# A change to a kernel

A Trainium2 kernel in raw Bass. Each change is traced through the code before it is run; then its result is given, and at the end why.

## The inputs

From the reference program:

~~~python
D_MODEL = 1024
BATCH = 1
SEQ = 512
DEPTH = 1
MEM_LEN = 256
RET_HEADS = 4
RET_HEAD_DIM = 128
RET_WIDTH = RET_HEADS * RET_HEAD_DIM
DIFF_HEADS = 4
DIFF_HALF_DIM = 64
DIFF_V_DIM = 2 * DIFF_HALF_DIM
DIFF_WIDTH = DIFF_HEADS * DIFF_V_DIM
MIX_WIDTH = RET_WIDTH + DIFF_WIDTH
IN_COLS = 4 * RET_WIDTH + 3 * DIFF_WIDTH
MEM_HEADS = 4
MEM_HEAD_DIM = D_MODEL // MEM_HEADS
D_FF = 2816
CHUNK = 128
Q_BLOCK = 128
EPS = 1e-6
NEG_BIG = -1e30
NEG_INF = -1e30
BIG = 1e30
NSA_HEADS = 16
NSA_GROUPS = 4
NSA_HPG = NSA_HEADS // NSA_GROUPS
NSA_DH = 64
NSA_SCALE = NSA_DH ** -0.5
CMP_BLOCK = 32
CMP_STRIDE = 16
CMP_HIDDEN = 128
SEL_BLOCK = 64
SEL_TOPK = 16
N_LOCAL_FORCED = 2
WINDOW = 512
SEL_QBLOCK = 32
WIN_QBLOCK = 128
ML_HEADS = 4
ML_DH = 128
ML_CHUNK = 64
CONV_WIDTH = 4
MEM_DH = 128
MEM_SCALE = MEM_DH ** -0.5
D_FF_2 = -(-8 * D_MODEL // (3 * 256)) * 256
N_BRANCH = 3
NSA_Q = NSA_HEADS * NSA_DH
NSA_KV = NSA_GROUPS * NSA_DH
ML_W = ML_HEADS * ML_DH
def setup_inputs(seed=0):
    out = dict(first_inputs(seed))
    for name, value in second_inputs(seed + 1).items():
        if name != "x":
            out[name + "_2"] = value
    return out
def setup_inputs(seed=0):
    import zlib
    import numpy as np
    out = dict(_drawn_inputs(seed))
    spreads = {}
    factors = {'norm_ffn1': 3.304,
     'ret_norm': 5.545,
     'diff_q_norm': 4.184,
     'diff_k_norm': 4.155,
     'diff_norm': 3.497,
     'norm_mem_q': 8.0,
     'norm_mem_kv': 8.0,
     'mem_q_norm': 8.0,
     'mem_k_norm': 8.0,
     'norm_ffn2': 6.054,
     'cmp_pe_k_2': 64.0,
     'ml_conv_b_2': 28.545,
     'g_mem_2': 5.377,
     'cmp_w1_k_2': 5.018,
     'cmp_w2_k_2': 5.064,
     'cmp_pe_v_2': 8.0,
     'ml_head_g_2': 8.0}
    for name, (base, spread) in spreads.items():
        noise = np.random.default_rng([zlib.crc32(name.encode()), seed]).standard_normal(out[name].shape)
        drawn = base * np.exp(spread * noise) if base else spread * noise
        out[name] = __import__('jax').numpy.asarray(drawn.astype(out[name].dtype))
    for name, factor in factors.items():
        out[name] = (out[name] * factor).astype(out[name].dtype)
    return out
~~~

## The kernel

This version passes the check below. Parts that the changes do not touch are left out, as marked.

~~~python
from contextlib import ExitStack, contextmanager
import numpy as np
import concourse.bass as bass
from concourse import mybir
F32 = mybir.dt.float32
F32R = mybir.dt.float32r
ACT = mybir.ActivationFunctionType
ALU = mybir.AluOpType
AX = mybir.AxisListType
P = 128
D = 1024
T = 512
M = 256
KD = D // P
TT = T // P
MT = M // P
FF = 2816
KF = FF // P
# ... lines 19 to 26 left out
RING = 4
CHUNKS = (4, 7, 4, 7)
EARLY = ((6, (0, 1)), (4, (2, 3)), (1, ()))
G_FFN1, G_MIX, G_MEMQ, G_MEMKV, G_FFN2, G_OUT, G_PRE2, G_MEM2, G_POST2, G_PREF2, G_POSTF2 = range(0, 88, 8)
# ... lines 31 to 37 left out
NPAR = C_PE + CMP_L
# ... lines 39 to 42 left out
K_CUM = 1024
K_CADD = 1536
# ... lines 45 to 55 stand in the diff
                longer=len(LONGER), **{f"free{b}": 1 for b in range(8)})
OUT_X = dict(products=8, splits=8, highs=8, hhis=KD, hlos=KD, xs=8, squares=8, sums=8)
OUT_Z = dict(products=8, splits=8, highs=8, hhis=KD, hlos=KD, free0=4, free1=4, squares=KD, sums=KD - 1)
ADD_Z = dict(stats=1, free3=1, rcp=1, roots=1, spreads=1, dve=KD, xs=KD, squares=KD, taken=KD - 1)
# ... lines 60 to 69 left out
MEMA = dict(products=16, splits=16, highs=16, free0=4, free1=4, free2=4, free4=4, free5=4, free6=8, free7=4, stats=4,
            spreads=4, sqs=4, rcp=4, rinv=4, normed=4, scores=8, negmax=8, dve=20, probs=8, turned=8, outs=8, hhis=KD,
            hlos=KD, plows=3, xs=8, squares=KD, sums=KD - 1, cleared=1)
# ... lines 73 to 108 left out
        self.base = {**{f"free{b}": 1 for b in range(8)}, "cats": 1, "xs": 1}
        self.turn, self.events = None, {}
    def at(self, name, more=0):
        value = self.base.get(name, 0) + more
        if self.turn is not None and self.events.get(name, 0):
            value = self.turn * self.events[name] + value
        return value
    def past(self, events, turns=1):
        for name, k in events.items():
            self.base[name] = self.base.get(name, 0) + k * turns
        for slot, k in slot_loads(events):
            self.base[f"loads{slot}"] = self.base.get(f"loads{slot}", 0) + k * turns
    @contextmanager
    def turns(self, engine, turns, events):
        with engine.Fori(0, turns) as i:
            self.turn = i
            self.events = {**events, **{f"loads{s}": k for s, k in slot_loads(events)}}
            yield i
        self.turn, self.events = None, {}
        self.past(events, turns)
def build(nc, xT, memT, mem2T, par, con, tab, headtab, w8, w7, w4, gatew, cmpw1, cmpw2, outT):
    with ExitStack() as ctx:
# ... lines 131 to 134 left out
        def sem(name):
            return ctx.enter_context(nc.semaphore(name))
        bank = [ctx.enter_context(nc.psum_tensor(f"bank{b}", [P, 512], F32)) for b in range(8)]
        x = sb("x", KD, T)
        hhi, hlo = sbr("hhi", KD, T), sbr("hlo", KD, T)
# ... lines 140 to 143 left out
        hid, hid_r = twofold("hid", KF, T)
# ... lines 145 to 148 left out
        slot = [sb(f"slot{s}", KD, P) for s in range(RING)]
        slot += [hid[:, t:t + 2, :].rearrange("p a (b c) -> p (a b) c", c=P) for t in (16, 20)]
        parts = [sbr(f"parts{s}", 2, KD, P) for s in range(2)]
        params = sb("params", NPAR)
# ... lines 153 to 158 left out
        rinv = sb("rinv", T)
        silu = sb("silu", 3, T)
# ... lines 161 to 165 left out
        ex = sb("ex", 3, T)
# ... lines 167 to 202 left out
        exm = (ex[:, 0, :], ex[:, 1, :], ex[:, 2, :], hid[:, 20, :])
        decay = hid[:, 18, :]
# ... lines 205 to 210 stand in the diff
        cat_low = [hid_r[:, k, :] for k in range(16)]
# ... lines 212 to 214 left out
        ms, root_ms = hp[:, 0:8], hp[:, 8:16]
# ... lines 216 to 234 left out
        params_loaded = sem("params_loaded")
# ... lines 236 to 244 left out
        free = [sem(f"bank{b}_free") for b in range(8)]
        products = sem("panel_products")
        stats = sem("sums_over_partitions")
# ... lines 248 to 251 left out
        rcp = sem("reciprocal_mean_square")
        spreads = sem("inverse_rms_spread")
        roots = sem("column_roots")
        meant = sem("column_means")
        taken = sem("squares_summed_by_columns")
# ... lines 257 to 260 left out
        hlos = sem("h_low_parts")
        xs = sem("x_tiles")
# ... lines 263 to 274 left out
        squares = sem("squares")
        sqs = sem("head_squares")
        hhis = sem("h_high_parts")
# ... lines 278 to 282 left out
        highs = sem("panel_high_parts")
# ... lines 284 to 289 stand in the diff
        zeros_set = sem("zeros_set")
        block = ctx.enter_context(nc.Block())
        @block.sync
        def _(sp):
# ... lines 294 to 297 left out
            for phase, (turns, events, ktiles) in enumerate(STREAM):
                c = slots_used(len(ktiles))
                per = {k: ktiles.count(k) for k in set(ktiles)}
                first = 0
# ... lines 302 to 414 left out
        def _(pool):
# ... lines 416 to 430 left out
            def split(nth, j, product=None, kt=KD, load=1, halves=False):
                if product != "act":
                    pool.wait_ge(loaded[j], 16 * n.at(f"loads{j}", load))
                    pool.wait_ge(products, n.at("products", product))
                w, (high, low) = slot[j][:, 0:kt, :], (parts[nth % 2][:, c, 0:kt, :] for c in range(2))
                if product != "act":
                    pool.tensor_tensor(high, w, nought.unsqueeze(2).to_broadcast([P, KD, P]), ALU.add).then_inc(highs, 1)
                pool.wait_ge(highs, n.at("highs", nth + 1))
                if halves:
                    pool.tensor_tensor(low[:, 0:4, :], w[:, 0:4, :], high[:, 0:4, :].bitcast(F32),
                                       ALU.subtract).then_inc(longer, 1)
                    w, high, low = w[:, 4:kt, :], high[:, 4:kt, :], low[:, 4:kt, :]
                pool.tensor_tensor(low, w, high.bitcast(F32), ALU.subtract).then_inc(splits, 1)
            def split_turns(turns, events, panels, last=None, between=None):
                with n.turns(pool, turns, events) as i:
                    for nth, j in enumerate(panels):
                        split(nth, j, "act" if last is None else last[nth] if nth < 2 else panels[nth - 2] + 1)
                        if nth == 1 and between is not None:
                            between(i)
            def cleared_before_turns():
# ... lines 451 to 458 stand in the diff
                    if q == 2:
                        cleared_before_turns()
                    split(q, q % RING, "act", CHUNKS[q // KD], halves=q in LONGER)
                    if q >= DOWN - 6:
                        add_square(q - DOWN + 6, q % 2)
                add_square(6, 0)
                n.past(FFN_DOWN)
            def out_product(events):
                cleared_before_turns()
                for q in range(KD):
                    split(q, q % RING, "act")
                    if q >= 2:
                        add_square(q - 2, q % 2)
# ... lines 472 to 478 stand in the diff
            for p in range(30):
                split(p, p % RING, "act" if 10 <= p < 28 else -KV1["products"] if p < 2 else p - 1, load=1 + p // RING)
            for a, k in enumerate(LATE[3:]):
                pool.wait_ge(hhis, n.at("hhis", LATE.index(k) + 1))
                pool.tensor_tensor(hlo[:, k, :], hid[:, k, :], hhi[:, k, :].bitcast(F32), ALU.subtract).then_inc(plows, 1)
# ... lines 484 to 490 left out
            n.past(NORM)
            for p in range(10):
# ... lines 493 to 508 stand in the diff
            pool.memset(ssum[:, :], 0.0).then_inc(zeros_set, 1)
# ... lines 510 to 524 left out
            with n.turns(pool, KD, MERGE):
                for q in range(6):
                    kt = (8, 8, 8, 4, 8, 4)[q]
                    high, low = (merge_parts[q][:, c, 0:kt, :] for c in range(2))
# ... lines 529 to 536 stand in the diff
            n = Counts()
            def panel(j, out, moving, stationary_tokens=False, k0=0, ks_=KD, start=True, stop=True, load=1):
                pe.wait_ge(loaded[j], 16 * n.at(f"loads{j}", load))
# ... lines 540 to 549 left out
            def h_panel(nth, out, stationary_tokens=False, ready=None, between=None, moving=(hhi, hlo),
                        kt=KD, start=True, stop=True, halves=None):
                high, low = (parts[nth % 2][:, c, :, :] for c in range(2))
                mhi, mlo = moving
# ... lines 554 to 581 left out
            def emptied(b, more=0):
                pe.wait_ge(free[b], n.at(f"free{b}", more))
# ... lines 584 to 593 left out
            def norm_columns(summed=None):
                if summed is None:
                    pe.wait_ge(sums, n.at("sums"))
                else:
                    pe.wait_ge(gsums, summed)
                emptied(3)
                for t in range(TT):
                    pe.matmul(bank[3][:, t:t + 1], ssum[:, t * P:(t + 1) * P], ones[:, 0:1], start=(t == 0), stop=False,
                              skip_group_check=True)
                pe.wait_ge(squares, n.at("squares"))
                for t in range(TT):
                    mm = pe.matmul(bank[3][:, t:t + 1], sq[:, 1, t * P:(t + 1) * P], ones[:, 0:1], start=False,
                                   stop=(t == TT - 1), skip_group_check=True)
                mm.then_inc(stats, 1)
            def tile_columns(k, freed=0):
                if k == 0:
                    emptied(3, freed)
                pe.wait_ge(squares, n.at("squares", k + 1))
                for t in range(TT):
                    mm = pe.matmul(bank[3][:, t:t + 1], sq[:, k % 2, t * P:(t + 1) * P], ones[:, 0:1],
                                   start=(k == 0 and t == 0), stop=(k == KD - 1 and t == TT - 1), skip_group_check=True)
                mm.then_inc(taken if k < KD - 1 else stats, 1)
# ... lines 616 to 620 left out
            def norm_of_tiles(events):
                for k in range(KD):
                    tile_columns(k, events.get("free3", 0))
                n.past(events)
                norm_spread()
            def norm_spread():
                pe.wait_ge(roots, n.at("roots", 1))
                for t in range(TT):
                    mm = pe.transpose(bank[3][:, t * P:(t + 1) * P], root_ms[:, t:t + 1].to_broadcast([P, P]), ident)
                mm.then_inc(spreads, 1)
# ... lines 631 to 642 stand in the diff
                    memory_norm()
                    n.past(MEM_NORM)
                for c, k in enumerate(CHUNKS):
                    for m in range(KD):
                        if c == 0:
                            emptied(m)
                        h_panel(c * KD + m, bank[m][:, :], ready=None if m else n.at("hlos", sum(CHUNKS[:c + 1])),
                                moving=stores[c % 2], kt=k, start=(c == 0), stop=(c == len(CHUNKS) - 1),
                                halves=LONGER.index(c * KD + m) if c * KD + m in LONGER else None)
                n.past(FFN_DOWN)
# ... lines 653 to 674 left out
            def causal_out(out, values, start=True):
                for j in range(TT):
                    mm = pe.matmul(out[:, j * P:T], values(j), PT[:, j, j * P:T], start=(start and j == 0),
                                   stop=(start and j == TT - 1), skip_group_check=not start)
# ... lines 679 to 688 stand in the diff
                if p == 0:
# ... lines 690 to 933 left out
            h_done = n.at("hlos")
            def query(p, a, b):
                out, (high, low) = bank[p % 2][:, :], (parts[p % 2][:, c, :, :] for c in range(2))
                if a == 0:
                    pe.wait_ge(splits, n.at("splits", p + 1))
                    if p >= 10:
# ... lines 940 to 952 stand in the diff
            def query_sums(h):
# ... lines 954 to 959 left out
                mm.then_inc(stats, 1)
# ... lines 961 to 985 left out
            def finished(p, a, b, low_parts=False):
                out, (high, low) = bank[p % 2][:, :], (parts[p % 2][:, c, :, :] for c in range(2))
                if a == 0 and not low_parts:
                    pe.wait_ge(splits, n.at("splits", p + 1))
                    emptied(p % 2, p // 2)
                for k in range(a, b):
                    if low_parts:
                        if k < 3:
# ... lines 994 to 1013 stand in the diff
            query(0, 0, 24)
# ... lines 1015 to 1050 left out
            last_pair(8)
            last_pair(9)
# ... lines 1053 to 1061 stand in the diff
                    if h == 0:
                        pe.wait_ge(mems, n.at("mems"))
# ... lines 1064 to 1455 left out
            with n.turns(pe, KD, MERGE):
                for q in range(6):
# ... lines 1458 to 1462 left out
                    else:
                        k0, kt = ((0, 8), (8, 4), (12, 4))[j]
                        moving = list(zip(cat_high, cat_low))[k0:k0 + kt]
                        pe.wait_ge(hlos, cat_lows + k0 + kt)
                    for k, (mhi, mlo) in enumerate(moving):
                        pe.matmul(bank[q % 2][:, :], high[:, k, :], mhi, start=(k == 0), stop=False)
                        pe.matmul(bank[q % 2][:, :], low[:, k, :], mhi, start=False, stop=False)
                    for k, (mhi, mlo) in enumerate(moving):
                        mm = pe.matmul(bank[q % 2][:, :], high[:, k, :], mlo, start=False, stop=(k == len(moving) - 1))
# ... lines 1472 to 1480 stand in the diff
        def _(act):
            n = Counts()
            act.dma_start(params[:, :], par).then_inc(params_loaded, 16)
# ... lines 1484 to 1490 left out
            def square(k, parity, source):
                if k >= 2 or n.base.get("sums", 0):
                    act.wait_ge(sums, n.at("sums", k - 1))
                act.activation(sq[:, parity, 0:source.shape[1]], source, ACT.Square).then_inc(squares, 1)
# ... lines 1495 to 1502 left out
            def root_table():
                at = roots_ready[0]
                act.activation(warm[:, at:at + 1], ones[:, 0:1], ACT.Sqrt)
                roots_ready[0] += 1
# ... lines 1507 to 1515 left out
            def copy(out, source, b, scale=1.0):
                act.activation(out, source, ACT.Copy, scale=scale).then_inc(free[b], 1)
            def high_part(nth, j, product, load=1, kt=KD):
                act.wait_ge(loaded[j], 16 * n.at(f"loads{j}", load))
                if product is not None:
                    act.wait_ge(products, n.at("products", product))
                act.activation(parts[nth % 2][:, 0, 0:kt, :], slot[j][:, 0:kt, :], ACT.Copy).then_inc(highs, 1)
# ... lines 1523 to 1534 left out
            def x_square(k):
                act.wait_ge(xs, n.at("xs", k + 1))
                square(k, k % 2, x[:, k, :])
            def z_square(k):
# ... lines 1539 to 1569 stand in the diff
                        act.activation(stores[0][0][:, k, :], hid[:, k, :], ACT.Copy).then_inc(hhis, 1)
            def x_squares_down(m):
                x_square_down(m)
                if m >= 3:
                    act.wait_ge(gsums, n.at("gsums", m - 2))
                act.activation(gsq[:, m % 2, :] if m else gsum[:, :], x[:, m, :], ACT.Square,
                               scale=params[:, G_OUT + m:G_OUT + m + 1]).then_inc(gsquares, 1)
# ... lines 1577 to 1619 left out
            def exponential(k, width):
                act.wait_ge(negmaxs, n.at("negmax", k + 1))
                act.activation(ex[:, k % 3, 0:width], sc[:, k % 2, 0:width], ACT.Exp, bias=negmax[:, k % 2:k % 2 + 1],
                               accum_out=esum[:, k % 3:k % 3 + 1]).then_inc(exps, 1)
            def place_turned(k, i, blocks):
# ... lines 1625 to 1639 stand in the diff
                act.wait_ge(products, n.at("products", 4 * (f + 1)))
# ... lines 1641 to 1646 left out
            act.wait_ge(rcp, n.at("rcp", 1))
            act.activation(root_ms, ms, ACT.Sqrt).then_inc(rinvs, 1)
            act.wait_ge(rinvs, n.at("rinv", 1))
# ... lines 1650 to 1667 left out
            def head_root(v, w=1):
                act.wait_ge(rcp, n.at("rcp", v + 1))
                if w == 2:
                    act.activation(rinv[:, :].rearrange("p (a b) -> p a b", b=64),
                                   ms[:, 0:8].unsqueeze(2).to_broadcast([P, 8, 64]), ACT.Sqrt).then_inc(rinvs, 1)
                else:
                    act.activation(root_ms[:, 0:4], ms[:, 0:4], ACT.Sqrt).then_inc(rinvs, 1)
# ... lines 1675 to 1680 left out
            def load_decay(i):
# ... lines 1682 to 1689 stand in the diff
                high_part(p, p % RING, p - 1, load=1 + p // RING)
# ... lines 1691 to 1694 left out
            act.wait_ge(stats, n.at("stats", 1))
# ... lines 1696 to 1767 left out
            def query_tiles(h):
                for c in range(2):
# ... lines 1770 to 1773 left out
                    made = act.activation(sqh[:, c, :], bank[c][:, :], ACT.Square)
# ... lines 1775 to 1779 left out
            def memory_exponentials(h, pair):
                act.wait_ge(negmaxs, n.at("negmax", 2 * h + pair + 1))
                for s in range(2):
                    a = 2 * pair + s
                    made = act.activation(exm[a][:, 0:M], bank[4 + pair][:, s * M:(s + 1) * M], ACT.Exp,
                                          bias=negmax4[:, a:a + 1], accum_out=esum[:, a:a + 1])
                made.then_inc(free[4 + pair], 1)
# ... lines 1787 to 1790 left out
            for h in range(HEADS):
# ... lines 1792 to 1798 stand in the diff
                        copy(hid[:, 2 * h - 2 + c, :], bank[(7, 2)[c]][:, :], (7, 2)[c])
                if h == HEADS - 1:
# ... lines 1801 to 1822 stand in the diff
            root_table()
            act.wait_ge(rcp, n.at("rcp", 1))
            act.activation(root_ms[:, :], ms[:, :], ACT.Sqrt).then_inc(roots, 1)
            act.wait_ge(spreads, n.at("spreads", 1))
            copy(rinv[:, :], bank[3][:, :], 3)
            for k in range(KD):
                act.wait_ge(h32s, n.at("h32s", k + 1))
                act.activation(hhi[:, k, :], h32[:, k, :], ACT.Copy).then_inc(hhis, 1)
# ... lines 1831 to 2027 left out
            for last in (False, True):
                with n.turns(act, 1 if last else KD - 1, MERGE):
                    for j in range(3):
# ... lines 2031 to 2035 left out
                        act.wait_ge(free[1], n.at("free1", j) if j < 1 else n.at("free1", j - 1))
                        act.activation(silu[:, j, :], bank[0][:, :], ACT.Sigmoid).then_inc(free[0], 1)
                        if j == 1:
                            merge_high(5, 4)
                            if not last:
                                merge_high(0, 3, load=2)
                        if j == 2 and not last:
# ... lines 2043 to 2054 stand in the diff
            n.past(ADD_Z_LAST)
        @block.vector
        def _(dve):
# ... lines 2058 to 2080 left out
            def column_mean():
                dve.wait_ge(stats, n.at("stats", 1))
                dve.tensor_scalar(ms[:, 0:4], bank[3][:, 0:4], 1.0 / D, EPS, ALU.mult, ALU.add).then_inc(meant, 1)
                means[0] += 1
                dve.wait_ge(meant, means[0])
                dve.reciprocal(ms[:, 0:4], ms[:, 0:4]).then_inc(rcp, 1)
                dve.wait_ge(free[3], n.at("free3", 1))
            def norm(g):
                column_mean()
                apply_norm(g)
                n.past(NORM)
            def tile(a, k):
                return a[:, bass.ds(k, 1), :].rearrange("p a t -> p (a t)")
            def low_part(c, k):
                high, low = (store[:, k, :] for store in stores[c % 2])
                at = sum(CHUNKS[:c]) + k
                dve.wait_ge(hhis, n.at("hhis", at + 1))
                dve.tensor_tensor(low, hid[:, at, :], high.bitcast(F32), ALU.subtract).then_inc(hlos, 1)
            def memory_squares(loads):
                dve.wait_ge(mem_loaded, 16 * loads)
                mean_step(dve.tensor_tensor(ssum[:, 0:M], memh[:, 0, :], memh[:, 0, :], ALU.mult))
                for k in range(1, KD):
                    mean_step(dve.tensor_tensor(sc[:, k % 2, 0:M], memh[:, k, :], memh[:, k, :], ALU.mult))
                    added = dve.tensor_tensor(ssum[:, 0:M], ssum[:, 0:M], sc[:, k % 2, 0:M], ALU.add)
# ... lines 2105 to 2118 stand in the diff
                    done += turns
                    for k in early:
                        low_part(0, k)
            def norm_memory(g):
                reciprocal_mean(0, 0, 1.0 / D, EPS, M)
                for k in range(KD):
                    last = scaled(memh[:, k, :], memh[:, k, :], params[:, g + k:g + k + 1], M)
                last.then_inc(mems, 1)
# ... lines 2127 to 2175 left out
                else:
                    dve.tensor_scalar(e, e, r, gate, ALU.mult, ALU.mult).then_inc(probs, 1)
# ... lines 2178 to 2191 stand in the diff
            ffn_down(G_MEMKV)
            norm(G_MIX)
            dve.tensor_tensor(gqk, params[:, C_MQ:C_MQ + 2], params[:, C_MK:C_MK + 2], ALU.mult).then_inc(dves, 1)
            dve.wait_ge(sqs, n.at("sqs", 1))
            dve.tensor_scalar(ms, ms, 1.0 / M, EPS, ALU.mult, ALU.add).then_inc(dves, 1)
            dve.wait_ge(dves, n.at("dve", 2))
            dve.reciprocal(ms, ms).then_inc(rcp, 1)
# ... lines 2199 to 2228 left out
            def row_difference(i, row):
# ... lines 2230 to 2236 left out
                s = step(dve.tensor_scalar(e0, e0, r0, None, ALU.mult))
                dve.wait_ge(dves, n.at("dve", s))
# ... lines 2239 to 2247 stand in the diff
                dve.wait_ge(normed, n.at("normed", NORM_R[i] + 1))
# ... lines 2249 to 2253 left out
                dve.tensor_tensor(hid[:, i, :], hid[:, i, :], silu[:, 0, :], ALU.mult).then_inc(cats, 1)
# ... lines 2255 to 2328 left out
            def memory_probs(h, pair):
# ... lines 2330 to 2333 left out
                for a in (2 * pair, 2 * pair + 1):
                    made = dve.tensor_scalar(exm[a][:, 0:M], exm[a][:, 0:M], rsm[:, a:a + 1], None, ALU.mult)
                made.then_inc(probs, 1)
            for h in range(HEADS):
# ... lines 2338 to 2341 left out
                dve.wait_ge(spreads, n.at("spreads", h + 1))
                for c in range(2):
                    dve.wait_ge(free[c], n.at(f"free{c}", h + 1))
                    q = (qs, ks)[h % 2][:, c, :]
                    made = dve.tensor_tensor(q, q, bank[3][:, :], ALU.mult)
                made.then_inc(normed, 1)
                memory_maxima(h, 0)
                memory_maxima(h, 1)
                memory_probs(h, 0)
# ... lines 2351 to 2368 stand in the diff
            dve.wait_ge(stats, n.at("stats", 1))
            dve.tensor_scalar(ms[:, 0:4], bank[3][:, 0:4], 1.0 / D, EPS, ALU.mult, ALU.add)
            mean_step(dve.tensor_scalar(sum_square[:, :], bank[3][:, 0:4], EPS / D, EPS * EPS, ALU.mult, ALU.add))
            mean_step(dve.scalar_tensor_tensor(ms[:, 4:8], bank[3][:, 4:8], 1.0 / D, sum_square[:, :], ALU.mult, ALU.add))
            dve.reciprocal(ms[:, :], ms[:, :]).then_inc(rcp, 1)
            dve.wait_ge(free[3], n.at("free3", 1))
# ... lines 2375 to 2562 left out
            with n.turns(dve, KD, MERGE) as i:
                for j in range(3):
                    dve.wait_ge(free[0], n.at("free0", j + 1))
                    dve.wait_ge(products, n.at("products", 2 * j + 2))
                    dve.tensor_tensor(ex[:, j, :], silu[:, j, :], bank[1][:, :], ALU.mult).then_inc(free[1], 1)
                    if j == 1:
                        dve.wait_ge(free[1], n.at("free1", 2))
                        dve.tensor_tensor(sc[:, 0, :], ex[:, 0, :], ex[:, 1, :], ALU.add).then_inc(dves, 1)
# ... lines 2571 to 2590 stand in the diff
TOTAL = {"xs": 1 + 2 * KD + 3 * KD}
# ... lines 2592 to 2624 left out
    I = {k: _np.asarray(v) for k, v in inputs.items()}
# ... lines 2626 to 2632 left out
    def ffn(w1, w3, w2, off3=0):
        for f in range(KF):
            w8.extend(_panels(_np, w1, [cols(f * P)]))
            w8.extend(_panels(_np, w3, [cols(off3 + f * P)]))
        k0 = 0
        for k in CHUNKS:
            for m in range(KD):
                {4: w4, 7: w7}[k].extend(_panels(_np, w2, [cols(m * P)], k0 * P, (k0 + k) * P))
            k0 += k
# ... lines 2642 to 2715 left out
~~~

## The check

Each version is built for the chip and then run in the instruction-level simulator with its race detector on. The run must end, and the outputs must be finite and agree with the reference within bounds. A version can fail by a data race, a semaphore race, a deadlock, NaN or inf, wrong values, a read of memory that it has not written, or a refusal by the build. The simulator fills memory that was never written with NaN and refuses most reads of bytes that still belong to an earlier tile.

## Change 1, to the kernel above

~~~diff
--- before.py
+++ after.py
@@ -45,11 +45,12 @@
 K_CMUL = K_CADD + TT * CMP_N
 NTAB = K_CMUL + TT * CMP_N
 NORM = dict(stats=1, free3=1, rcp=1, roots=1, spreads=1, h32s=KD, hhis=KD, hlos=KD)
+RAW = dict(stats=1, free3=1, rcp=1, roots=1, spreads=1, hhis=KD, hlos=KD)
 START = dict(squares=KD, gsums=KD - 2)
 CLEAR = dict(cleared=1)
 DOUBLE = dict(gsquares=KD, gsums=KD - 2)
 PRE2 = dict(stats=1, free3=2, rcp=1, roots=1, spreads=2, h32s=KD, hhis=KD, hlos=KD, xs=KD)
-FFN_UP = dict(products=4, splits=4, highs=4, free0=2, free1=2)
+FFN_UP = dict(products=4, splits=4, highs=4, free0=2, free1=2, silus=2, gscaled=2)
 DOWN = len(CHUNKS) * KD
 LONGER = (KD, 3 * KD)
 FFN_DOWN = dict(products=DOWN, splits=DOWN, highs=DOWN, hhis=KF, hlos=KF, squares=KD, sums=KD - 1,
@@ -205,6 +206,7 @@
         v_gated, gate_decay = big8[:, 0:TT, :], big8[:, TT:2 * TT, :]
         quarter = tables_r[:, 0:2 * TT * P].rearrange("p (c k n) -> p c k n", c=2, k=TT)
         merge_parts = (parts[0], parts[1], parts[0], quarter, parts[1], quarter)
+        cross_high, cross_low = hid_r[:, 8:16, :], hid_r[:, 0:8, :]
         memt = memh_r[:, :, :].rearrange("p (a b) m -> p a (b m)", b=2)
         cat_high = [qs_r[:, 0, :], qs_r[:, 1, :], ks_r[:, 0, :], ks_r[:, 1, :], vs_r[:, :], o_r[:, 0, :], o_r[:, 1, :],
                     var_r[:, :], *(PT_r[:, k, :] for k in range(TT)), *(memt[:, k, :] for k in range(4))]
@@ -284,6 +286,8 @@
         splits = sem("panels_split")
         mspreads = sem("gate_maxima_spread")
         msums = sem("memory_squares_summed")
+        silus = sem("gates_activated")
+        gscaled = sem("gates_scaled_by_the_norm")
         longer = sem("first_half_of_a_longer_panel_split")
         gsquares = sem("squares_with_gain")
         gsums = sem("sums_with_gain")
@@ -451,8 +455,15 @@
                 clear_sum(0)
                 n.past(CLEAR)
                 pool.wait_ge(cleared, n.at("cleared"))
+            def ffn_split(nth, made):
+                high, low = (parts[nth][:, c, :, :] for c in range(2))
+                pool.wait_ge(highs, made + nth + 1)
+                pool.tensor_tensor(low, slot[nth][:, :, :], high.bitcast(F32), ALU.subtract).then_inc(splits, 1)
             def ffn(memory=False):
-                split_turns(KF // 2, FFN_UP, range(4))
+                for nth in (2, 3):
+                    split(nth, nth, "act")
+                n.past(FFN_UP)
+                split_turns(KF // 2 - 1, FFN_UP, range(4))
                 if memory:
                     n.past(MEM_NORM)
                 for q in range(DOWN):
@@ -472,7 +483,9 @@
                 add_square(6, 0)
                 n.past(events)
             n.past(START)
-            n.past(NORM)
+            for u in range(2):
+                ffn_split(u, n.at("highs"))
+            n.past(RAW)
             ffn(True)
             n.past(NORM)
             n.past(KV1)
@@ -493,16 +506,18 @@
                 split(p, p % RING, "act" if p >= 2 else p - 1, load=1 + p // RING)
             for a in range(3):
                 pool.wait_ge(hhis, n.at("hhis", a + 4))
-                pool.tensor_tensor(hlo[:, a + 3, :], hid[:, a + 3, :], hhi[:, a + 3, :].bitcast(F32),
+                pool.tensor_tensor(cross_low[:, a + 3, :], hid[:, a + 3, :], cross_high[:, a + 3, :].bitcast(F32),
                                    ALU.subtract).then_inc(plows, 1)
             clear_sum(0)
             pool.wait_ge(cleared, n.at("cleared", 1))
             for p in range(10, 16):
                 split(p, p % RING, "act")
                 add_square(p - 10, p % 2)
+            ffn_split(0, n.at("highs", MEMA["highs"]))
             add_square(6, 0)
+            ffn_split(1, n.at("highs", MEMA["highs"]))
             n.past(MEMA)
-            n.past(NORM)
+            n.past(RAW)
             ffn(True)
             n.past(PRE2)
             pool.wait_ge(stats, n.at("stats"))
@@ -529,8 +544,10 @@
                     pool.wait_ge(highs, n.at("highs", q + 1))
                     pool.tensor_tensor(low, slot[q][:, 0:kt, :], high.bitcast(F32), ALU.subtract).then_inc(splits, 1)
             out_product(OUT_Z)
+            for u in range(2):
+                ffn_split(u, n.at("highs"))
             n.past(ADD_Z)
-            n.past(NORM)
+            n.past(RAW)
             ffn()
         @block.tensor
         def _(pe):
@@ -631,12 +648,55 @@
             def norm():
                 norm_columns()
                 norm_spread()
-            def ffn(memory=False):
-                h_done = n.at("hlos")
-                with n.turns(pe, KF // 2, FFN_UP):
+            def raw_high(nth, each=None):
+                high, low = (parts[nth][:, c, :, :] for c in range(2))
+                pe.wait_ge(splits, n.at("splits", nth + 1))
+                emptied(nth)
+                for k in range(KD):
+                    pe.wait_ge(hhis, n.at("hhis", k + 1))
+                    pe.matmul(bank[nth][:, :], high[:, k, :], hhi[:, k, :], start=(k == 0), stop=False)
+                    pe.matmul(bank[nth][:, :], low[:, k, :], hhi[:, k, :], start=False, stop=False)
+                    if each is not None:
+                        each(k)
+            def raw_low(nth):
+                for k in range(KD):
+                    pe.wait_ge(hlos, n.at("hlos", k + 1))
+                    mm = pe.matmul(bank[nth][:, :], parts[nth][:, 0, k, :], hlo[:, k, :], start=False, stop=(k == KD - 1))
+                mm.then_inc(products, 1)
+            def start_turn():
+                raw_high(0)
+                raw_low(0)
+                raw_high(1)
+                norm_columns(n.at("gsums"))
+                raw_low(1)
+                norm_spread()
+            def memory_turn():
+                pe.wait_ge(xs, n.at("xs", -1))
+                raw_high(0)
+                norm_columns()
+                raw_low(0)
+                pe.wait_ge(xs, n.at("xs"))
+                raw_high(1)
+                norm_spread()
+                raw_low(1)
+            def branches_turn():
+                raw_high(0, lambda k: tile_columns(k))
+                raw_high(1)
+                norm_spread()
+                raw_low(0)
+                raw_low(1)
+            def ffn(first_half, memory=False):
+                first_half()
+                n.past(RAW)
+                emptied(0, 1)
+                h_panel(2, bank[0][:, :])
+                emptied(1, 1)
+                h_panel(3, bank[1][:, :])
+                n.past(FFN_UP)
+                with n.turns(pe, KF // 2 - 1, FFN_UP):
                     for u in range(2):
                         emptied(0, u)
-                        h_panel(2 * u, bank[0][:, :], ready=h_done if u == 0 else None)
+                        h_panel(2 * u, bank[0][:, :])
                         emptied(1, u)
                         h_panel(2 * u + 1, bank[1][:, :])
                 if memory:
@@ -679,10 +739,7 @@
                 return mm
             pe.wait_ge(consts_loaded, 16)
             n.past(START)
-            norm_columns(n.at("gsums"))
-            norm_spread()
-            n.past(NORM)
-            ffn(True)
+            ffn(start_turn, True)
             def memory_pass(p):
                 q, at = p % 4, 2 * (p // 4)
                 pe.wait_ge(loaded[p % RING], 16 * n.at(f"loads{p % RING}", 2 + p // RING * 2))
@@ -940,13 +997,14 @@
                         pe.wait_ge(xs, n.at("xs", p - 9))
                     else:
                         emptied(p % 2, p // 2)
+                mhi, mlo = (cross_high, cross_low) if p >= 10 else (hhi, hlo)
                 for m in range(a, b):
                     k = m // 2 if m < 16 else m - 16
                     if p == 0 and m < 16:
                         pe.wait_ge(hhis, h_done - KD + k + 1)
                     elif p == 0:
                         pe.wait_ge(hlos, h_done - KD + k + 1)
-                    mm = pe.matmul(out, (low if m < 16 and m % 2 else high)[:, k, :], (hhi if m < 16 else hlo)[:, k, :],
+                    mm = pe.matmul(out, (low if m < 16 and m % 2 else high)[:, k, :], (mhi if m < 16 else mlo)[:, k, :],
                                    start=(m == 0), stop=(m == 23))
                 if b == 24:
                     mm.then_inc(products, 1)
@@ -994,20 +1052,20 @@
                             pe.wait_ge(hlos, n.at("hlos", k + 1))
                         else:
                             pe.wait_ge(plows, n.at("plows", k - 2))
-                        pe.matmul(out, high[:, k, :], hlo[:, k, :], start=False, stop=False)
+                        pe.matmul(out, high[:, k, :], cross_low[:, k, :], start=False, stop=False)
                     else:
                         pe.wait_ge(hhis, n.at("hhis", k + 1))
-                        pe.matmul(out, high[:, k, :], hhi[:, k, :], start=(k == 0), stop=False)
-                        pe.matmul(out, low[:, k, :], hhi[:, k, :], start=False, stop=False)
+                        pe.matmul(out, high[:, k, :], cross_high[:, k, :], start=(k == 0), stop=False)
+                        pe.matmul(out, low[:, k, :], cross_high[:, k, :], start=False, stop=False)
             def last_pair(p):
                 out, (high, low) = bank[p % 2][:, :], (parts[p % 2][:, c, :, :] for c in range(2))
                 for k in (6, 7):
                     pe.wait_ge(hhis, n.at("hhis", k + 1))
-                    pe.matmul(out, high[:, k, :], hhi[:, k, :], start=False, stop=False)
-                    pe.matmul(out, low[:, k, :], hhi[:, k, :], start=False, stop=False)
+                    pe.matmul(out, high[:, k, :], cross_high[:, k, :], start=False, stop=False)
+                    pe.matmul(out, low[:, k, :], cross_high[:, k, :], start=False, stop=False)
                 for k in (6, 7):
                     emptied((7, 2)[k - 6], HEADS)
-                    mm = pe.matmul(out, high[:, k, :], hlo[:, k, :], start=False, stop=(k == 7))
+                    mm = pe.matmul(out, high[:, k, :], cross_low[:, k, :], start=False, stop=(k == 7))
                 mm.then_inc(products, 1)
             for b in range(8):
                 emptied(b)
@@ -1053,9 +1111,7 @@
             for p in range(10, 16):
                 query(p, 0, 24)
             n.past(MEMA)
-            norm()
-            n.past(NORM)
-            ffn(True)
+            ffn(memory_turn, True)
             def second_keys(h, a=0, b=KD):
                 if a == 0:
                     pe.wait_ge(loaded[h], 16 * n.at(f"loads{h}", 1))
@@ -1472,9 +1528,10 @@
                     mm.then_inc(products, 1)
             out_product(OUT_Z)
             norm()
-            norm_of_tiles(ADD_Z)
-            n.past(NORM)
-            ffn()
+            n.past({name: ADD_Z[name] for name in ("stats", "free3", "rcp", "roots", "spreads")})
+            n.past({name: ADD_Z[name] for name in ("dve", "xs")})
+            ffn(branches_turn)
+            n.past({name: ADD_Z[name] for name in ("squares", "taken")})
             norm()
             n.past(ADD_Z_LAST)
         @block.scalar
@@ -1539,31 +1596,40 @@
                 act.wait_ge(products, n.at("products", k + 1))
                 square(k, k % 2, bank[k % 2][:, :])
                 copy(hid[:, k, :], bank[k % 2][:, :], k % 2)
-            def norm(ffn=False):
-                if ffn:
-                    for u in range(2):
-                        high_part(u, u, u - RING if n.base.get("products", 0) else None)
+            def raw_tile(k, g):
+                act.activation(hhi[:, k, :], x[:, k, :], ACT.Copy, scale=params[:, g + k:g + k + 1]).then_inc(hhis, 1)
+            def norm():
                 column_root()
                 for k in range(KD):
                     act.wait_ge(h32s, n.at("h32s", k + 1))
                     act.activation(hhi[:, k, :], h32[:, k, :], ACT.Copy).then_inc(hhis, 1)
                 n.past(NORM)
+            def up_turn(last, first=False):
+                for u in range(2):
+                    if u == 0 and not first:
+                        high_part(2, 2, 1)
+                    elif u and not last:
+                        high_part(4, 0, 3, load=2)
+                    act.wait_ge(free[0], n.at("free0", u + 1))
+                    act.activation(silu[:, u, :], ex[:, u, :], ACT.Silu).then_inc(silus, 1)
+                    if u == 0:
+                        high_part(3, 3, 2)
+                    elif not last:
+                        high_part(5, 1, 4, load=2)
             def ffn_up():
+                root_table()
+                act.wait_ge(rcp, n.at("rcp", 1))
+                act.activation(root_ms[:, 0:4], ms[:, 0:4], ACT.Sqrt).then_inc(roots, 1)
+                high_part(2, 2, 1)
+                act.wait_ge(spreads, n.at("spreads", 1))
+                copy(rinv[:, :], bank[3][:, :], 3)
+                n.past(RAW)
+                up_turn(False, True)
+                n.past(FFN_UP)
                 for part in EARLY:
                     last = part == EARLY[-1]
-                    with n.turns(act, part[0], FFN_UP):
-                        for u in range(2):
-                            if u == 0:
-                                high_part(2, 2, 1)
-                            elif not last:
-                                high_part(4, 0, 3, load=2)
-                            act.wait_ge(products, n.at("products", 2 * u + 1))
-                            act.wait_ge(free[1], n.at("free1", u - 1) if u else n.at("free1"))
-                            act.activation(silu[:, u, :], bank[0][:, :], ACT.Silu).then_inc(free[0], 1)
-                            if u == 0:
-                                high_part(3, 3, 2)
-                            elif not last:
-                                high_part(5, 1, 4, load=2)
+                    with n.turns(act, part[0] - (part == EARLY[0]), FFN_UP):
+                        up_turn(last)
                     if not last:
                         act.wait_ge(free[1], n.at("free1"))
                     for k in part[1]:
@@ -1625,15 +1691,19 @@
                 act.wait_ge(turned, n.at("turned", k + 1))
                 copy(PT[:, 0:blocks, i * P:(i + 1) * P],
                      bank[6][:, 0:blocks * P].rearrange("p (a b) -> p a b", a=blocks), 6)
+            act.wait_ge(params_loaded, 16)
+            for u in range(2):
+                high_part(u, u, None)
             for k in range(KD):
                 if k % 2 == 0:
                     act.wait_ge(x_loaded[k // 2], 16)
+                raw_tile(k, G_FFN1)
+            for k in range(KD):
                 if k >= 2:
                     act.wait_ge(gsums, max(1, k - 2))
                 act.activation(sq[:, k % 2, :], x[:, k, :], ACT.Square).then_inc(squares, 1)
             act.wait_ge(consts_loaded, 16)
             n.past(START)
-            norm(ffn=True)
             ffn_of_memory(1)
             norm()
             for f in range(2):
@@ -1682,8 +1752,8 @@
                 act.dma_start(decay, headtab[i]).then_inc(decays, 16)
             def load_slope(i):
                 act.dma_start(strip, headtab[HEADS + i]).then_inc(strips, 16)
-            def high_tile(k):
-                act.activation(hhi[:, k, :], hid[:, k, :], ACT.Copy).then_inc(hhis, 1)
+            def high_tile(k, high=hhi):
+                act.activation(high[:, k, :], hid[:, k, :], ACT.Copy).then_inc(hhis, 1)
             def dense_high(p, since=10):
                 if p == since:
                     act.wait_ge(splits, n.at("splits", p))
@@ -1792,7 +1862,7 @@
                 query_tiles(h)
                 if h == HEADS - 1:
                     for k in range(3):
-                        high_tile(k)
+                        high_tile(k, cross_high)
                 if h >= 1:
                     for c in range(2):
                         act.wait_ge(outs, n.at("outs", 2 * h - 1 + c))
@@ -1801,22 +1871,24 @@
                     for k in range(3, 6):
                         b = (7, 2)[k % 2]
                         act.wait_ge(free[b], n.at(f"free{b}", k // 2 + 1))
-                        high_tile(k)
+                        high_tile(k, cross_high)
                 memory_exponentials(h, 0)
                 memory_exponentials(h, 1)
                 place_pair(h, 0)
                 place_pair(h, 1)
             for c in range(2):
                 act.wait_ge(outs, n.at("outs", 7 + c))
-                act.activation(hhi[:, 6 + c, :], bank[(7, 2)[c]][:, :], ACT.Copy).then_inc(hhis, 1)
+                act.activation(cross_high[:, 6 + c, :], bank[(7, 2)[c]][:, :], ACT.Copy).then_inc(hhis, 1)
             act.dma_start(memh[:, :, :], mem2T).then_inc(mem_loaded, 16)
-            for p in range(10, 16):
-                high_part(p, p % RING, p - 1, load=1 + p // RING)
-                x_square(p - 10)
-            for k in range(KD - 2, KD):
-                x_square(k)
+            for p in range(10, 18):
+                if p < 17:
+                    high_part(p, p % RING, p - 1, load=1 + p // RING)
+                act.wait_ge(xs, n.at("xs", p - 10 + 1))
+                raw_tile(p - 10, G_FFN2)
+                if p == 17:
+                    high_part(17, 1, 16, load=5)
+                square(p - 10, p % 2, x[:, p - 10, :])
             n.past(MEMA)
-            norm(ffn=True)
             ffn_of_memory(2)
             act.wait_ge(products, n.at("products"))
             act.dma_start(w1c[:, :, :], cmpw1).then_inc(cmp_loaded, 16)
@@ -2043,12 +2115,14 @@
                             merge_high(1, 5, load=2)
             n.past(CLEAR)
             out_product(big8, dves, n.at("dve"), OUT_Z, z_square)
+            for u in range(2):
+                high_part(u, u, 0)
             column_root()
             for k in range(KD):
                 act.wait_ge(xs, n.at("xs", k + 1))
+                raw_tile(k, G_PREF2)
                 tile_square(k, x[:, k, :])
             n.past(ADD_Z)
-            norm(ffn=True)
             ffn_up()
             ffn_down(z_square_down)
             column_root()
@@ -2105,14 +2179,24 @@
                     if k < KD - 1:
                         mean_step(added)
                 added.then_inc(msums, 1)
+            def raw_low(k, g, more=0):
+                dve.wait_ge(hhis, n.at("hhis", more + k + 1))
+                dve.scalar_tensor_tensor(hlo[:, k, :], x[:, k, :], params[:, g + k:g + k + 1], hhi[:, k, :].bitcast(F32),
+                                         ALU.mult, ALU.subtract).then_inc(hlos, 1)
             def ffn_up(loads=None):
+                column_mean()
+                n.past(RAW)
                 done = 0
                 for turns, early in EARLY:
                     if done and loads and turns == EARLY[1][0]:
                         memory_squares(loads)
                     with n.turns(dve, turns, FFN_UP) as i:
                         for u in range(2):
-                            dve.wait_ge(free[0], n.at("free0", u + 1))
+                            dve.wait_ge(products, n.at("products", 2 * u + 1))
+                            dve.tensor_tensor(ex[:, u, :], bank[0][:, :], rinv[:, :], ALU.mult).then_inc(free[0], 1)
+                            dve.wait_ge(silus, n.at("silus", u + 1))
+                            dve.tensor_tensor(silu[:, u, :], silu[:, u, :], rinv[:, :], ALU.mult).then_inc(gscaled, 1)
+                            dve.wait_ge(gscaled, n.at("gscaled", u + 1))
                             dve.wait_ge(products, n.at("products", 2 * u + 2))
                             dve.tensor_tensor(tile(hid, i * 2 + (2 * done + u)), silu[:, u, :], bank[1][:, :],
                                               ALU.mult).then_inc(free[1], 1)
@@ -2178,14 +2262,15 @@
             no_mask = tables[:, K_CAUS:K_CAUS + M]
             for s in (*free, cats, xs):
                 dve.sem_inc(s, 1)
+            dve.wait_ge(params_loaded, 16)
+            for k in range(KD):
+                raw_low(k, G_FFN1)
             for k in range(1, KD - 1):
                 dve.wait_ge(squares, k + 1)
                 if k >= 2:
                     dve.wait_ge(gsums, k - 1)
                 dve.tensor_tensor(ssum[:, :], sq[:, 0, :] if k == 1 else ssum[:, :], sq[:, k % 2, :], ALU.add).then_inc(gsums, 1)
-            dve.wait_ge(params_loaded, 16)
             n.past(START)
-            norm(G_FFN1)
             dve.wait_ge(tables_loaded, 16)
             dve.tensor_scalar(tables[:, K_CAUS:K_CAUS + T], tables[:, K_CAUS:K_CAUS + T], -1.0, None, ALU.mult)
             ffn_up(1)
@@ -2239,9 +2324,9 @@
                 if 4 * i + row >= 2:
                     dve.wait_ge(turned, n.at("turned", 4 * i + row - 1))
                 dve.scalar_tensor_tensor(o_sb[:, row % 2, 0:width], e1, r1, e0, ALU.mult, ALU.add).then_inc(probs, 1)
-            def low_tile(k, nth, count=1):
+            def low_tile(k, nth, count=1, high=hhi, low=hlo):
                 dve.wait_ge(hhis, n.at("hhis", nth))
-                dve.tensor_tensor(hlo[:, k, :], hid[:, k, :], hhi[:, k, :].bitcast(F32), ALU.subtract).then_inc(hlos, count)
+                dve.tensor_tensor(low[:, k, :], hid[:, k, :], high[:, k, :].bitcast(F32), ALU.subtract).then_inc(hlos, count)
             def retention_head(i):
                 spread_scaled(NORM_R[i], hid[:, i, :], free[7], n.at("free7", 1 + 2 * i + 2))
             def gate_head(i):
@@ -2351,18 +2436,20 @@
                 memory_probs(h, 1)
                 if h == HEADS - 1:
                     for k in range(3):
-                        low_tile(k, k + 1, 1 if k < 2 else KD - 2)
+                        low_tile(k, k + 1, 1 if k < 2 else KD - 2, cross_high, cross_low)
             for c in range(2):
                 dve.wait_ge(hhis, n.at("hhis", 7 + c))
                 b = (7, 2)[c]
-                dve.tensor_tensor(hlo[:, 6 + c, :], bank[b][:, :], hhi[:, 6 + c, :].bitcast(F32),
+                dve.tensor_tensor(cross_low[:, 6 + c, :], bank[b][:, :], cross_high[:, 6 + c, :].bitcast(F32),
                                   ALU.subtract).then_inc(free[b], 1)
             for m in range(KD):
                 dve.wait_ge(products, n.at("products", 8 + m + 1))
                 dve.tensor_tensor(x[:, m, :], bank[m % 2][:, :], x[:, m, :], ALU.add).then_inc(xs, 1)
+                if m >= 1:
+                    raw_low(m - 1, G_FFN2, KD)
+            raw_low(KD - 1, G_FFN2, KD)
             assert done[0] == MEMA["dve"], done
             n.past(MEMA)
-            norm(G_FFN2)
             ffn_up(2)
             ffn_down(G_MEM2, double=True)
             dve.tensor_tensor(gain[:, :], params[:, G_OUT:G_OUT + KD], params[:, G_PRE2:G_PRE2 + KD], ALU.mult)
@@ -2571,20 +2658,21 @@
                 dve.wait_ge(free[1], n.at("free1", 3))
                 dve.wait_ge(dves, n.at("dve", 1))
                 dve.tensor_tensor(tile(big8, i), sc[:, 0, :], ex[:, 2, :], ALU.add).then_inc(dves, 1)
-            def add_z(z, g, events):
+            def add_z(z, g, events, following=None):
                 column_mean()
-                for k in range(KD + 1):
+                for k in range(KD + 2):
                     if k < KD:
                         scaled(z[:, k, :], z[:, k, :], params[:, g + k:g + k + 1]).then_inc(dves, 1)
-                    if k >= 1:
+                    if 1 <= k <= KD:
                         dve.wait_ge(dves, n.at("dve", k))
                         dve.tensor_tensor(x[:, k - 1, :], x[:, k - 1, :], z[:, k - 1, :], ALU.add).then_inc(xs, 1)
+                    if k >= 2 and following is not None:
+                        raw_low(k - 2, following)
                 n.past(events)
             n.past(CLEAR)
             low_parts(big8)
             n.past(OUT_Z)
-            add_z(hid, G_POST2, ADD_Z)
-            norm(G_PREF2)
+            add_z(hid, G_POST2, ADD_Z, G_PREF2)
             ffn_up()
             ffn_down(into_x=False)
             add_z(big8, G_POSTF2, ADD_Z_LAST)
~~~

### Trace

1. Hunks, in order.
- `RAW` is `NORM` without `h32s`. `FFN_UP` gains `silus=2, gscaled=2`.
- `cross_high` = `hid_r` tiles 8..15, `cross_low` = tiles 0..7. Semaphores `silus`, `gscaled` are new.
- Pool: `ffn_split`, a peeled first turn, `cross_low` for tiles 3..5, `RAW` for `NORM`.
- PE: `raw_high`, `raw_low`, three opening turns (banks 0, 1, 3), `query`/`finished`/`last_pair` on the cross buffers, `ADD_Z` split up.
- ACT: `raw_tile`, `up_turn`, new `ffn_up`, start loop, p = 10..17 loop, `out_product` tail.
- DVE: `raw_low`, `ffn_up` scaling by `rinv` through `ex`/`silu`, start, MEMA tail, `add_z(following)`.

2. Arithmetic. The raw operand is x·g. DVE makes `ex = bank0·rinv`, ACT makes Silu(ex), DVE multiplies by `rinv` and then by bank 1. That is silu(r·a)·(r·b), equal to the old value since the column factor commutes with the product. `raw_low` is x·g − hhi in fp32, the same split as before. Gains are G_FFN1, G_FFN2, G_PREF2 on both ACT and DVE.

3. Turn counts. DVE runs 6+4+1 = 11. ACT runs 1 + (6−1) + 4 + 1 = 11. PE and Pool each run 1 + 10. After six turns hid tiles 0..11 exist, which serve `early` (0,1), as before. Totals agree.

4. Start. ACT makes highs 1 and 2, then hhis 1..8 after each `x_loaded`, then squares. Pool's `ffn_split(u, 0)` waits highs 1, 2 and gives splits 1, 2. PE waits splits 1, free0 ≥ 1 (DVE's `sem_inc`), hhis k+1, then hlos k+1. DVE's `raw_low` waits hhis before reading x, so ACT's load wait covers it, and `params_loaded` is waited directly. Could ACT's square k=2 (`gsums` ≥ 1) lock up with DVE? DVE needs hhis 8 first, which ACT issued before any square; then k=1 needs squares 2, given without a wait. It drains. `norm_columns(n.at("gsums"))` wants 6, and DVE's k=1..6 gives 6.

5. First turn on the other engines. ACT's order is root, `high_part(2,2,1)`, wait spreads, copy `rinv`. In `branches_turn` products 1 comes after `norm_spread`, which needs only roots, already issued. In `memory_turn` and `start_turn` products 1 comes before spreads without needing them. No cycle. PE `emptied(0,1)` is met by DVE's first `ex` write; `emptied(1,1)` by the first hid product, which needs silus 1. `high_part(4,0,3,load=2)` wants products 3 before silu u=1; panel 2 needs free0 +1. `high_part(5,1,4)` wants panel 3, needing free1 +1, and DVE gives that from silus 1. It closes.

6. Buffer reuse in a middle turn. ACT rewrites `silu[:, u]` after free0 +u+1. The old reader is the hid product of the previous turn, earlier on DVE than the `ex` op that raises free0; DVE is strict FIFO by the Trainium skill's queue description, and the old explicit free1 wait is thus replaced by a later DVE completion. `ex[:, u]` is rewritten by DVE after it waited silus for the previous read. DVE's in-place silu multiply is fenced by `gscaled`, a same-engine read-after-write that the skill's VectorE page says does need a wait. `rinv` is rewritten only after a later rcp from DVE on the printed paths. Bank 0 now has PE and DVE only, guarded by products and free0.

7. MEMA, cross buffers. Tiles 0..5 are read from hid, high to tiles 8..13; low goes back in place over tiles 0..5, after hhis says ACT has read them. Tiles 6, 7 come from banks 7, 2. Panels 8 and 9 go through `finished`/`last_pair`, 10..15 through `query` with p ≥ 10; all use cross names, while panels 0..7 keep hhi/hlo. Do hid tiles 8..15 hold the memory keys or values at that time? The deciding allocation lines are left out; no printed line puts anything there in this phase: `exm[3]` is tile 20, the slots are 16..17 and 20..21.

8. MEMA, new tail. ACT's `raw_tile(0)` waits xs 1, which follows products 9, hence PE has finished all hhi/hlo readers. DVE m=0: products 9, xs 1. m=1: products 10, xs 2, then `raw_low(0)` wanting hhis KD+1. ACT gave it at p=10 after products 9. Middle, m=4: `raw_low(3)` wants ACT p=13, whose high part needs products 12; DVE is already past 13. Last: `raw_tile(7)` needs xs 8 from products 16, and `raw_low(7)` follows. Hlos base is 1+1+6 = 8 from `low_tile`, so raw lows count 9..16, as PE expects after `past(MEMA)`.

9. Panels 16, 17. Slots 0 and 1 at load 5 equal load 1 after MEMA's four. Their waits are products 15 and 16, so parts[0] and parts[1] are free. Pool waits highs 17, adds square 6, then waits highs 18. ACT square 6 needs sums 5; square 7 needs sums 6, both given within Pool's loop. `high_part(17)` does not depend on Pool's `add_square(6)`. PE waits xs −1 (bank 0's last read, m=6), and full xs before bank 1. Correct.

10. Last FFN. Both high parts wait all OUT_Z products, and PE pasts ADD_Z's free3 and roots, so `tile_columns(k)` with freed=0 waits the right `emptied(3)`. Squares and taken are held back until after the FFN, so squares k+1 is right, and the held counts enter before the final `norm()`. ACT's `raw_tile(k)` needs xs k+1 after `column_root`; DVE's `raw_low(k-2)` trails the add by one step. At k=2, x tile 1 is added, then hhis 1 is wanted, which needs xs 1 only. At k=9 only `raw_low(7)` runs. Accumulation in bank 3 alternates with bank 0; the groups are in different banks.

11. Legality. `raw_tile` is a Copy with a [P,1] scale pointer; the ScalarE page allows scale as a per-partition pointer for any function, though it notes special operand handling for Copy. The printed code uses a pointer scale only with Square, so a builder refusal is a small residual. `scalar_tensor_tensor` takes SBUF tensors starting at partition 0 and a params column; `ex` from bank 0 and `rinv` uses one PSUM input. Both are legal.

12. Weighing. No cycle, unguarded reuse or miscount appears in the printed lines. The riskiest new access is overwriting hhi with `raw_tile(0)` while panels 10..15 run; it closes by `act.wait_ge(xs, n.at("xs", p - 10 + 1))` with those panels on `cross_high`. What remains is hid tiles 8..15 and the omitted stream code. The forecast is a pass.

Verdict before the run: it passes the check (chance of passing: 77 in 100).

### Result

The version passed the check.

## Why change 1 passed

A near version failed with a data race:

~~~text
PsumBankConflict: PSUM bank conflict (core 0): PE WRITE(bank0) and the earlier DVE READ(bank0) both use PSUM bank 0, partitions 0-31, and nothing orders them: the earlier instruction is DVE instruction #486 and engine PE is only synchronized with DVE instructions through #484.
Prior Instruction I-13074 : DVE TensorTensor wait:S[panel_products]>=143 out=[dt.float32@x_set+3072:[[4096, 128], [1, 512]]] in=[dt.float32@bank0_set:[[512, 128], [1, 512]], dt.float32@x_set+3072:[[4096, 128], [1, 512]]] op=AluOpType.add  update:S[x_tiles]++1
[cut]
~~~

From that version to this one:

~~~diff
--- before.py
+++ after.py
@@ -672,7 +672,9 @@
                 norm_spread()
             def memory_turn():
+                pe.wait_ge(xs, n.at("xs", -1))
                 raw_high(0)
                 norm_columns()
                 raw_low(0)
+                pe.wait_ge(xs, n.at("xs"))
                 raw_high(1)
                 norm_spread()
~~~

The riskiest spot is the first write of bank 0 in `memory_turn`. MEMA's last eight products are drained by DVE's `x[:, m, :]` adds, which read `bank[m % 2]` and raise only `xs`, so `emptied(0)` inside `raw_high` says nothing about them. The raw tiles also let PE start early: its first matmul needs `hhis` 1 of the new set, which ACT gives after the first `xs`.

The last read of bank 0 is m = 6, the seventh add. `pe.wait_ge(xs, n.at("xs", -1))` asks for exactly that, and `pe.wait_ge(xs, n.at("xs"))` covers bank 1's m = 7 before `raw_high(1)`.

The near version lacks both waits. Its message names the add with output offset 3072 = 6·512, so m = 6, waiting products 143 = 128 + 15. PE knew DVE only through #484. That is likely the m = 5 add, observed by `query(15)` through `xs` 6, with `raw_low(4)` between it and #486. The PE instruction is not printed; it is likely the first matmul of `raw_high(0)`. No bank 1 conflict is shown: `norm_columns()` before `raw_high(1)` already waits for ACT's last square, which ACT issues after its wait for the full `xs`, so by the printed code the second added wait repeats an order that exists.

The deciding rule comes from the message and the PSUM page: two engines on one bank and quadrant must be ordered.

On a chip. No chip run of this version is shown, and a pass in the simulator leaves that open.

The trace in hindsight. The forecast was right. Step 9 decided it: "PE waits xs −1 (bank 0's last read, m=6), and full xs before bank 1", the two waits that the near version lacks. Step 12 ranked the overwrite of `hhi` as the riskiest access instead, which is safe but is not where the near version broke. The recounted values hold: `hlos` 8 from `low_tile`, products 15 and 16 for panels 16 and 17, 11 turns. The result settles two doubts for the build and simulator: Copy with a pointer scale is accepted, and the cross buffers in `hid` tiles 8 to 15, where step 7 rested on left-out allocation lines, conflict with nothing.

To carry over. When a change lets PE begin a new product before a later stage has finished, find the last reader of each PSUM bank and the semaphore that this reader raises; a wait on the usual `free` count does not cover a reader that comes after the instructions that raise that count and raises another one.
